# A change to a kernel

A Trainium2 kernel in raw Bass. Each change is traced through the code before it is run; then its result is given, and at the end why.

## The inputs

From the reference program:

~~~python
D_MODEL = 1024
BATCH = 1
SEQ = 256
DEPTH = 2
HEAD_DIM = 64
DSA_HEADS = 4
DSA_TOPK = 256
IDX_HEADS = 8
IDX_DIM = 32
FOX_HEADS = 6
NSA_HEADS = 6
NSA_KV_GROUPS = 2
NSA_HPG = NSA_HEADS // NSA_KV_GROUPS
NSA_CMP_LEN = 32
NSA_CMP_STRIDE = 16
NSA_SEL_BLOCK = 64
NSA_SEL_N = 16
NSA_WINDOW = 512
NSA_Q_BLOCK = 64
Q_BLOCK = 128
ROPE_THETA = 10000.0
LN_EPS = 1e-5
ALPHA = (2.0 * DEPTH) ** 0.25
BETA = (8.0 * DEPTH) ** -0.25
DSA_W = DSA_HEADS * HEAD_DIM
FOX_W = FOX_HEADS * HEAD_DIM
NSA_W = NSA_HEADS * HEAD_DIM
NSA_KV_W = NSA_KV_GROUPS * HEAD_DIM
MIX_W = DSA_W + FOX_W + NSA_W
IN_WIDTH = sum(w for _, w in IN_SPLITS)
MIX_WIDTH = D_MODEL
CONV_WIDTH = MIX_WIDTH // 2
CONV_GROUPS = 4
CONV_WIN = 31
DN_WIDTH = MIX_WIDTH - CONV_WIDTH
DN_HEADS = 4
DN_HEAD_DIM = DN_WIDTH // DN_HEADS
SHORT_CONV = 4
CHUNK = 64
D_FF_DENSE = 2816
N_EXPERTS = 8
TOP_K = 2
D_FF_EXPERT = 3584
N_DENSE = (DEPTH + 1) // 2
N_MOE = DEPTH // 2
DEEPNORM_ALPHA = (2 * DEPTH) ** 0.25
def setup_inputs(seed=0):
    out = dict(first_inputs(seed))
    for name, value in second_inputs(seed + 1).items():
        if name != "x":
            out[name + "_2"] = value
    return out
def setup_inputs(seed=0):
    import zlib
    import numpy as np
    out = dict(_drawn_inputs(seed))
    spreads = {}
    factors = {'b_ada': 8.0,
     'cmp_pe': 8.0,
     'ln_g': 2.718,
     'ln_b': 2.946,
     'conv_dw_b_2': 5.875,
     'conv_ln_g_2': 5.596,
     'conv_ln_b_2': 7.428,
     'out_norm_g_2': 8.0}
    for name, (base, spread) in spreads.items():
        noise = np.random.default_rng([zlib.crc32(name.encode()), seed]).standard_normal(out[name].shape)
        drawn = base * np.exp(spread * noise) if base else spread * noise
        out[name] = __import__('jax').numpy.asarray(drawn.astype(out[name].dtype))
    for name, factor in factors.items():
        out[name] = (out[name] * factor).astype(out[name].dtype)
    return out
~~~

## The kernel

This version passes the check below. Parts that the changes do not touch are left out, as marked.

~~~python
import math
from contextlib import ExitStack
import numpy as np
import concourse.bass as bass
from concourse import mybir
P = 128
D = 1024
T = 256
NT = T // P
KD = D // P
DEPTH = 2
HD = 64
# ... lines 13 to 16 left out
CMP_LEN, CMP_STRIDE = 32, 16
# ... lines 18 to 20 left out
LN_EPS = 1e-5
# ... lines 22 to 43 left out
CONV_WIN = 31
SHORT = 4
DH = 4
# ... lines 47 to 54 left out
FE_PART = 512
# ... lines 56 to 71 left out
        half = dim // 2
# ... lines 73 to 121 left out
    def add(self, name, bank, frees=1):
        self.fills[bank] += 1
        before = self.frees[bank]
        self.frees[bank] += frees
        self.of[name] = Job(bank, self.fills[bank], before, self.frees[bank])
# ... lines 127 to 157 left out
    def add(name, bank, frees=1):
        jobs.add((l, name), bank, frees)
# ... lines 160 to 197 left out
        for half in range(2):
# ... lines 199 to 202 left out
LAST_USE = {"ada0": "ada0", "ada1": "ada1", "ada2": "ada2", "ada3": "ada3", "ada4": "gb0", "ada5": "gb1",
            "idx_q": "ikw", "dsa_q": "dkv", "fox_v": "ff", "fox_q": "fq2", "fox_k": "fk2", "nsa_q": "nq2",
            "nsa_kc": "ks", "nsa_vs": "kwg", "cmp_w1": "ch", "gate0": "gt01", "gate1": "gt11",
            "wout0": "wo10", "wout1": "wo11"}
W_IN2 = [("c_gate", 512), ("c_val", 0), ("k", 1536), ("q", 1024), ("v", 2048), ("z", 2560)]
# ... lines 208 to 213 stand in the diff
NFF = D_FF // FF_PART
NDOWN = -(-KF // 4)
def plan_mixer(jobs, m):
    def add(name, bank, frees=1):
        jobs.add(("mix", m, name), bank, frees)
    for n in range(4):
# ... lines 220 to 248 stand in the diff
    for n in range(4):
        add(f"xT{n}", n)
# ... lines 251 to 256 left out
    def add(name, bank, frees=1):
        jobs.add(("moe", 0, name), bank, frees)
# ... lines 259 to 265 left out
def build(nc, A, out_dram):
# ... lines 267 to 269 left out
    AX = mybir.AxisListType.X
# ... lines 271 to 322 left out
    with ctx:
        def sb(name, shape, dtype=fp32):
            return place[0].enter_context(nc.sbuf_tensor(name, shape, dtype))
        place = [ctx]
        semaphores = {}
        def S(name):
            if name not in semaphores:
                semaphores[name] = ctx.enter_context(nc.semaphore(name))
            return semaphores[name]
# ... lines 332 to 334 left out
        uT = sb("uT", [P, KD, T])
# ... lines 336 to 376 left out
        mix = sb("mix", [P, NT, D])
# ... lines 378 to 395 left out
        cvec = sb("cvec", [P, 2, P])
        decay_in = sb("decay_in", [P, 2, DH])
        ong = sb("ong", [P, DK])
        hpad = sb("hpad", [P, 4, T + CONV_WIN - 1])
# ... lines 400 to 409 stand in the diff
        sz = sb("sz", [P, NT, 512])
        ktok = sb("ktok", [P, NT, 512])
        vnew = ktok
        kT = sb("kT", [P, DH, T])
        vb = sb("vb", [P, NT, 512])
        kdec = sb("kdec", [P, 512])
        decay = sb("decay", [P, NT, 512])
# ... lines 417 to 426 stand in the diff
        cstat, cmv = sb("cstat", [P, NT, 6]), sb("cmv", [P, NT, 4])
        osq, eps_col = sb("osq", [P, DK]), sb("eps_col", [P, 1])
# ... lines 429 to 464 left out
        def take(pe, job):
            if job.free_before:
                pe.wait_ge(bank_free[job.bank], job.free_before)
            return bank[job.bank]
        def filled(eng, job):
            eng.wait_ge(bank_full[job.bank], job.fill)
            return bank[job.bank]
        def weights(pe, name):
            n = load_at[name]
            pe.wait_ge(slot_loaded[n % RING], loaded[name])
            _, k, width, _ = loads[n]
            return ring[:, n % RING, 0:k * width].rearrange("p (k n) -> p k n", k=k)
# ... lines 477 to 497 left out
        def copied(eng, job):
            eng.wait_ge(bank_free[job.bank], job.free_after)
        def chain(eng, sem):
            count = [0]
            def link(ins):
                count[0] += 1
                ins.then_inc(sem, 1)
                eng.wait_ge(sem, count[0])
# ... lines 506 to 597 left out
        def _(pe):
# ... lines 599 to 613 left out
            def done(ins, j):
                ins.then_inc(bank_full[j.bank], 1)
# ... lines 616 to 676 left out
            for l in range(DEPTH):
# ... lines 678 to 790 left out
                def head_qk(kind, h):
# ... lines 792 to 797 left out
                    if kind == "cmp":
                        src = raw["nq01"][r, h // 2, :] if h < 4 else raw["nq2"][r, 0, :]
# ... lines 800 to 803 left out
                def scores(n):
# ... lines 805 to 820 left out
                    def add(o, w, m):
                        ins = mm(o, w, m, start=first[0], stop=False, skip_group_check=True)
                        first[0] = False
                        return ins
# ... lines 825 to 927 left out
            def transposes4(b, src):
                for h in range(4):
                    last = nc.tensor.transpose(b[:, h * P:(h + 1) * P], src(h), C("ident"))
                return last
            pe.wait_ge(S("const2_loaded"), 16)
            def mixer(m):
                q = DEPTH + 2 * m
                J = lambda name: jobs["mix", m, name]
# ... lines 936 to 953 stand in the diff
                n0, n1 = CONV_WIN * 4, SHORT * 12 + 12
# ... lines 955 to 958 left out
                for i in range(NT):
# ... lines 960 to 974 stand in the diff
                for i in range(NT):
                    mm(b[:, DH * i:DH * i + DH], C("tri_le"), sm["g"][:, i, 0:DH], start=True, stop=True)
                    last = mm(b[:, 8 + DH * i:8 + DH * i + DH], C("ones"), sm["g"][:, i, 0:DH], start=True, stop=True)
                done(last, j)
                for i in range(NT):
                    j = J(f"dm{i}")
                    b = take(pe, j)
                    for h in range(DH):
                        mm(b[:, hs_(h)], sm["g"][:, i, h:h + 1].broadcast_to([P, P]), C("tri_le"), start=(h == 0), stop=False,
# ... lines 984 to 989 stand in the diff
                for i in range(NT):
# ... lines 991 to 1008 stand in the diff
                    done(heads4(take(pe, j), lambda h: kT[:, h, tile(i)], lambda h: kT[:, h, tile(i)]), j)
# ... lines 1010 to 1015 stand in the diff
                    copied(pe, J(f"A{i}"))
                    done(transposes4(b, lambda h: Lw[:, i, hs_(h)]), j)
                for i in range(NT):
                    j = J(f"aT{i}")
# ... lines 1020 to 1037 stand in the diff
                        else:
                            copied(pe, J(f"D{i}.{s - 1}"))
                            copied(pe, J(f"E{i}.{s - 1}"))
                        j = J(f"Y{i}.{s}")
# ... lines 1042 to 1047 stand in the diff
                            j = J(f"D{i}.{s}")
# ... lines 1049 to 1054 stand in the diff
                done(heads4(take(pe, j), lambda h: XT[:, 0, hs_(h)], lambda h: vb[:, 0, hs_(h)]), j)
                copied(pe, J("vn0"))
# ... lines 1057 to 1070 left out
                done(heads4(take(pe, j), lambda h: XT[:, 1, hs_(h)], lambda h: vb[:, 1, hs_(h)]), j)
                copied(pe, J("vn1"))
# ... lines 1073 to 1092 stand in the diff
                for n in range(NFF):
                    hi, lo = ff_parts(n)
# ... lines 1095 to 1224 left out
        def _(act):
            link = chain(act, S("act_chain"))
            go = nc.scalar.activation
            def free(ins, j):
                ins.then_inc(bank_free[j.bank], 1)
            def copy(out, in_, scale=1.0):
                return go(out, in_, ACT.Copy, scale=scale)
            def norm_scale(q):
                for i in range(NT):
                    act.wait_ge(S("var_ready"), NT * q + i + 1)
                    go(lnmv[:, i, 2:3], lnmv[:, i, 1:2], ACT.Sqrt).then_inc(S("std_ready"), 1)
# ... lines 1236 to 1238 left out
            for l in range(DEPTH):
                for q in range(4):
                    copied(act, jobs[shift_scale_of(l, q)])
                for m in (1, 3):
                    j = jobs[l, f"xT{m}"]
                    b = filled(act, j)
                    for k in (2 * m, 2 * m + 1):
                        last = go(uT[:, k, :], b[:, (k % 2) * T:(k % 2 + 1) * T], ACT.Identity, bias=adac[:, k:k + 1],
                                  scale=adac[:, 8 + k:9 + k])
# ... lines 1248 to 1271 left out
                go(ff[:, 1, :], ff[:, 2, :], ACT.Ln, bias=1.0).then_inc(S("log1p_ready"), 1)
# ... lines 1273 to 1297 left out
                go(ch[:, 0, :, :], filled(act, j)[0:HD, 0:60], ACT.Exp, scale=-1.0).then_inc(S("ch_exp"), 1)
# ... lines 1299 to 1306 left out
                for n, (kind, i, heads, keys) in enumerate(GROUPS):
# ... lines 1308 to 1311 left out
                    if kind == "cmp":
                        copied(act, jobs[l, f"S{n}"])
                        go(p_sb[:, n % 2, 0:NHC], cmp_s[:, i, :, :], ACT.Exp).then_inc(S("cmp_p_ready"), 1)
# ... lines 1315 to 1318 left out
                    for m in range(len(heads)):
                        last = go(p_sb[:, n % 2, m * keys:(m + 1) * keys], b[:, m * keys:(m + 1) * keys], ACT.Exp,
                                  bias=stat[:, n % 4, 0, m:m + 1], accum_out=stat[:, n % 4, 1, m:m + 1])
                    free(last, j)
                gate_copy(3)
                for i in range(NT):
                    for c in range(2):
                        copied(act, jobs[l, f"gt{c}{i}"])
                    go(sg[:, i, :], sg[:, i, :], ACT.Silu).then_inc(S("gate_silu_done"), 1)
# ... lines 1328 to 1336 left out
            def mixer(m):
                q = DEPTH + 2 * m
                J = lambda name: jobs["mix", m, name]
                hs_ = lambda h: slice(h * P, (h + 1) * P)
                tile = lambda i: slice(i * P, (i + 1) * P)
                two = lambda a: a.rearrange("p (f t) -> p f t", f=2)
# ... lines 1343 to 1349 left out
                act.wait_ge(S("dt_ready"), m + 1)
                link(go(sm["za"][:, :, 0:DH], sm["z"][:, :, 0:DH], ACT.Abs))
# ... lines 1352 to 1372 stand in the diff
                for i in range(NT):
                    j = J(f"dm{i}")
                    b = filled(act, j)
                    for h in range(DH):
                        last = go(decay[:, i, hs_(h)], b[:, hs_(h)], ACT.Exp, bias=sm["ncum"][:, i, h:h + 1])
# ... lines 1378 to 1406 stand in the diff
                j = J("S1")
                free(copy(S1[:, :], filled(act, j)[:, :]), j)
# ... lines 1409 to 1421 left out
                        .then_inc(S("orms_ready"), 1)
                j = J("vn1")
# ... lines 1424 to 1429 stand in the diff
                norm_scale(q)
            def dense():
                J = lambda name: jobs["ffn", 0, name]
                def split_hi(m):
# ... lines 1434 to 1440 left out
                    for half in range(2):
                        copy(hi[:, half * k:(half + 1) * k, :], w[:, half * k:(half + 1) * k, :]).then_inc(S("ff_hi_ready"), 1)
# ... lines 1443 to 1445 left out
                for m in range(4):
                    j = J(f"xT{m}")
                    copy(u_hi[:, 2 * m:2 * m + 2, :], filled(act, j)[:, :]).then_inc(S("u_hi_ready"), 1)
                split_hi(1)
                for n in range(NFF):
# ... lines 1451 to 1457 left out
                    copy(h_hi[:, 2 * n:2 * n + 2, :], hs[:, n % 2, :].rearrange("p (f t) -> p f t", f=2)).then_inc(S("h_hi_ready"), 1)
# ... lines 1459 to 1461 left out
            def experts():
                copy_xT(("moe", 0))
                act.wait_ge(S("gap_ready"), 1)
                go(gates[:, :, 1], gates[:, :, 0], ACT.Exp).then_inc(S("gap_exp"), 1)
                go(long[:, 0, 0:1], gates[:, 0, 0:1], ACT.Silu).then_inc(S("silu_table"), 1)
# ... lines 1467 to 1469 left out
                with act.Fori(0, nitems) as n:
                    for p in range(NPIECE):
                        act.wait_ge(piece_loaded[p % MOE_RING], n * (16 * NPIECE // MOE_RING) + 16 * (p // MOE_RING + 1))
                        copy(piece_hi(p), piece_raw(p)).then_inc(S("hi_ready"), 1)
                        if p == 2:
                            act.wait_ge(S("picks_full"), n + 1)
                            copy(pickT[:, :, :], bank[6][:, 0:NT * P].rearrange("p (i s) -> p i s", i=NT)).then_inc(S("picks_copied"), 1)
                        q = (p - 4) // 4
                        if p % 4 == 0 and 0 <= q < NQ:
                            act.wait_ge(S("piece_used"), n * NPIECE + (4 * q + 2))
                            go(hse[:, q % 2, :], bank[2 * (q % 2)][:, :], ACT.Silu).then_inc(S("gate_silu"), 1)
# ... lines 1481 to 1487 left out
                    copy(ye[:, 512:D], bank[7][:, :]).then_inc(S("ye_copied"), 1)
# ... lines 1489 to 1494 left out
        def _(pool):
# ... lines 1496 to 1513 left out
            def mixer(m):
                J = lambda name: jobs["mix", m, name]
                pool.wait_ge(S("x_ready"), NT * (DEPTH + 2 * m))
# ... lines 1517 to 1536 stand in the diff
                        copied(pool, J(f"LT{i}"))
                        if s > 1:
# ... lines 1539 to 1548 left out
        def _(dve):
            link = chain(dve, S("dve_chain"))
            tt, ts, stt = nc.vector.tensor_tensor, nc.vector.tensor_scalar, nc.vector.scalar_tensor_tensor
            def free(ins, j):
                ins.then_inc(bank_free[j.bank], 1)
# ... lines 1554 to 1576 left out
            def norm(q, i, z):
                link(nc.vector.bn_aggr(lnmv[:, i, 0:2], lnst[:, i, :, :]))
                ts(lnmv[:, i, 1:2], lnmv[:, i, 1:2], LN_EPS, None, ALU.add).then_inc(S("var_ready"), 1)
# ... lines 1580 to 1583 left out
                stt(x[:, i, :], x[:, i, :], lnmv[:, i, 3:4], lnb[:, :], ALU.mult, ALU.add).then_inc(S("x_ready"), 1)
# ... lines 1585 to 1599 left out
            def shift_scale(l, q):
                j = jobs[shift_scale_of(l, q)]
                b = filled(dve, j)
                part = slice(4 * q, 4 * q + 4)
                at = 4 * q if l == 0 else 0
                free(stt(adac[:, part], b[:, at:at + 4], 0.0 if q < 2 else 1.0, vec_bada(l)[:, part], ALU.add, ALU.add), j)
            def ada_step(l, q, k, upto=KD):
# ... lines 1607 to 1610 left out
                ins = stt(w[:, 0, :], w[:, k, :], vec_c(k), w[:, 0, :], ALU.mult, ALU.add)
                if k < upto - 1:
                    link(ins)
                else:
                    ins.then_inc(S("ada_next" if l and q < 4 else "ada_summed"), 1)
# ... lines 1616 to 1624 left out
            for l in range(DEPTH):
# ... lines 1626 to 1666 left out
                for n, (i, heads) in enumerate(ISCORES):
# ... lines 1668 to 1671 left out
                    for m, h in enumerate(heads):
                        r = relu[:, n % 2, m * keys:(m + 1) * keys]
                        acc = isc[:, i, 0:keys]
                        if h == 0:
                            ins = ts(acc, r, iw[:, i, h:h + 1], None, ALU.mult)
                        else:
                            ins = stt(acc, r, iw[:, i, h:h + 1], acc, ALU.mult, ALU.add)
# ... lines 1679 to 1710 left out
                for v in range(2):
                    for g in range(NSA_GROUPS):
                        rows_g = slice(HD * g, HD * g + HD)
                        taps = b[rows_g, v * T:(v + 1) * T].rearrange("p (c r) -> p r c", r=CMP_STRIDE)
# ... lines 1715 to 1746 left out
                def row_max(n):
# ... lines 1748 to 1753 left out
                    ins = nc.vector.tensor_reduce(nmax, view, AX, ALU.max, negate=True)
                    ins.then_inc(S("max_ready"), 1)
# ... lines 1756 to 1808 left out
                for i in range(NT):
                    dve.wait_ge(S("gate_silu_done"), NT * l + i + 1)
                    tt(mix[:, i, :], mix[:, i, :], sg[:, i, :], ALU.mult).then_inc(S("mix_ready"), 1)
# ... lines 1812 to 1829 left out
            def mixer(m):
                q = DEPTH + 2 * m
                J = lambda name: jobs["mix", m, name]
                hs_ = lambda h: slice(h * P, (h + 1) * P)
                by_head = lambda a: a.rearrange("p (h d) -> p h d", h=DH)
                per_head = lambda a: a.unsqueeze(2).broadcast_to([P, DH, P])
# ... lines 1836 to 1855 left out
                copied(dve, J("c_val01"))
                copied(dve, J("c_val23"))
# ... lines 1858 to 1903 stand in the diff
                    j = J(f"kt{i}")
# ... lines 1905 to 1919 stand in the diff
                    b = filled(dve, j)
# ... lines 1921 to 1923 left out
                for i in range(NT):
# ... lines 1925 to 1930 stand in the diff
                    link(tt(by_head(X[:, i, :]), by_head(Lw[:, i, :]), all_heads(C("level0")), ALU.mult))
                    link(tt(by_head(X[:, i, :]), by_head(X[:, i, :]), all_heads(C("ident")), ALU.add))
                    copied(dve, J(f"LT{i}"))
                    link(tt(by_head(XT[:, i, :]), by_head(LT[:, i, :]), all_heads(const2[:, lv:lv + P]), ALU.mult))
# ... lines 1935 to 1953 stand in the diff
                                j = J(f"{name}{i}.{s}")
                                b = filled(dve, j)
# ... lines 1956 to 1967 stand in the diff
                j = J("o1")
                b = filled(dve, j)
                copied(dve, J("qS"))
                free(tt(o[:, 1, :], b[:, :], oi[:, :], ALU.add), j)
# ... lines 1972 to 1977 stand in the diff
                    else:
# ... lines 1979 to 1984 left out
                    tt(o[:, i, :], o[:, i, :], sz[:, i, :], ALU.mult).then_inc(S("delta_ready"), 1)
                residual(q, ("mix", m), "wo", z2)
            def dense():
                J = lambda name: jobs["ffn", 0, name]
                def split_lo(m):
# ... lines 1990 to 1992 left out
                    for half in range(2):
                        part = slice(half * k, (half + 1) * k)
                        dve.wait_ge(S("ff_hi_ready"), 2 * m + half + 1)
                        tt(lo[:, part, :], w[:, part, :], hi[:, part, :].bitcast(fp32), ALU.subtract).then_inc(S("ff_split"), 1)
                split_lo(0)
                for m in range(4):
                    j = J(f"xT{m}")
                    b = filled(dve, j)[:, :].rearrange("p (k t) -> p k t", k=2)
                    part = slice(2 * m, 2 * m + 2)
# ... lines 2002 to 2004 left out
                for n in range(NFF):
# ... lines 2006 to 2011 left out
                    part = slice(2 * n, 2 * n + 2)
# ... lines 2013 to 2017 left out
            def experts():
# ... lines 2019 to 2032 left out
                tt(gates[:, :, 0], best[:, :, 1], best[:, :, 0], ALU.subtract).then_inc(S("gap_ready"), 1)
# ... lines 2034 to 2068 left out
                def evacuate(count):
                    for half in range(2):
# ... lines 2071 to 2075 left out
                        tt(lo, b, hi.bitcast(fp32), ALU.subtract).then_inc(S("xe_ready"), 1)
                pick_tokens(0)
                for i in range(NT):
                    for c in range(2):
                        cs = slice(512 * c, 512 * c + 512)
                        ts(total[:, i, cs], x[:, i, cs], ALPHA, None, ALU.mult).then_inc(S("acc_added"), 1)
                evacuate(0)
                nitems = dve.value_load(items[0:1, 4 * NE:4 * NE + 1], min_val=NE, max_val=2 * NE - 1)
                with dve.Fori(0, nitems) as n:
                    for p in range(NPIECE):
                        dve.wait_ge(S("hi_ready"), n * NPIECE + (p + 1))
                        tt(piece_lo(p), piece_raw(p), piece_hi(p).bitcast(fp32), ALU.subtract).then_inc(S("lo_ready"), 1)
# ... lines 2088 to 2096 left out
                        if p % 4 == 3 and 0 <= q < NQ:
                            dve.wait_ge(S("he_hi_ready"), n * NQ + (q + 1))
                            part = slice(4 * q, 4 * q + 4)
# ... lines 2100 to 2117 left out
def kernel(**inputs):
# ... lines 2119 to 2124 left out
    for name in _INS:
        a = _np.ascontiguousarray(inputs[name])
        arrays[f"in_{name}_dram"] = a
        A[name] = nc.dram_tensor(f"in_{name}_dram", a.shape, _mybir.dt.from_np(a.dtype), kind="ExternalInput").ap()
    for name, a in (("const", _CONST), ("const2", _CONST2)):
        arrays[f"in_{name}_dram"] = a
        A[name] = nc.dram_tensor(f"in_{name}_dram", a.shape, _mybir.dt.float32, kind="ExternalInput").ap()
# ... lines 2132 to 2139 left out
~~~

## The check

Each version is built for the chip and then run in the instruction-level simulator with its race detector on. The run must end, and the outputs must be finite and agree with the reference within bounds. A version can fail by a data race, a semaphore race, a deadlock, NaN or inf, wrong values, a read of memory that it has not written, or a refusal by the build. The simulator fills memory that was never written with NaN and refuses most reads of bytes that still belong to an earlier tile.

## Change 1, to the kernel above

~~~diff
--- before.py
+++ after.py
@@ -208,6 +208,8 @@
 LOGITS2 = 3072
 MIX_SMALL = 9
 QKV = ["k", "q", "v"]
+Z_AFTER_Y = {2: 0, 3: 1, 4: 2, 5: 4, 6: 6}
+Z_AFTER_E = {4: 3, 5: 5, 6: 7}
 QKV_CHUNK = {"q": 0, "k": DH, "v": 2 * DH}
 LEVELS = 7
 FF_PART = 256
@@ -220,29 +222,23 @@
         add(f"xT{n}", n)
     add("c_gate01", 4); add("c_gate23", 5); add("c_val01", 6); add("c_val23", 7)
     add("vw", 0); add("ba", 1)
-    for n, name in enumerate(("k01", "k23", "q01", "q23", "v01", "v23")):
-        add(name, n + 2)
-    add("z0", 0); add("z1", 1)
-    add("gc", 2); add("dm0", 3); add("dm1", 4)
-    add("kt0", 6); add("kt1", 7); add("vt0", 0); add("vt1", 1)
-    add("ss", 5)
-    add("kn0", 2); add("kn1", 5)
-    add("A0", 6); add("A1", 7); add("at0", 3); add("at1", 4)
-    add("LT0", 0); add("LT1", 1); add("aT0", 2); add("aT1", 5)
-    add("ct0", 2); add("ct1", 5)
+    add("k01", 2); add("k23", 3); add("q01", 4); add("q23", 5)
+    add("gc", 0); add("dm0", 6); add("dm1", 7)
+    add("kt0", 2); add("kt1", 3); add("v01", 1); add("ss", 0)
+    add("kn0", 5); add("kn1", 0); add("v23", 4)
+    add("A0", 2); add("A1", 3); add("at0", 1); add("at1", 7)
+    add("LT0", 5); add("LT1", 0); add("aT0", 6); add("aT1", 7)
     for s in range(1, LEVELS):
-        if s == 3:
-            add("cb0", 2); add("cb1", 5)
         for name, b in (("Y0", 6), ("Y1", 7), ("D0", 0), ("E0", 3), ("D1", 1), ("E1", 4)):
             if s < LEVELS - 1 or name[0] != "D":
                 add(f"{name}.{s}", b)
-    add("vn0", 6); add("S1", 7); add("o0", 0)
-    add("kS", 1); add("qS", 3)
-    add("vn1", 5); add("o1", 6)
-    add("yd0", 7); add("yd1", 1)
-    for i in range(NT):
-        for c in range(2):
-            add(f"wo{i}{c}", [0, 3, 4, 2][2 * i + c])
+        if s == 1:
+            add("vt0", 2); add("vt1", 5)
+    add("z0", 2); add("z1", 5)
+    add("vn0", 6); add("S1", 7); add("o0", 3); add("kS", 4); add("qS", 6); add("vn1", 7); add("o1", 3)
+    add("ct0", 0); add("ct1", 1); add("cb0", 0); add("cb1", 1)
+    add("wo00", 2); add("wo01", 5); add("wo10", 0); add("wo11", 1)
+    add("yd0", 4); add("yd1", 6)
 def plan_dense(jobs):
     def add(name, bank, frees=1):
         jobs.add(("ffn", 0, name), bank, frees)
@@ -400,10 +396,9 @@
         cacc = sb("cacc", [P, 4, T])
         sig = sb("sig", [P, 4, T])
         cn = sig[:, :, :].rearrange("p f t -> p (f t)").rearrange("p (i n) -> p i n", i=NT)
-        ptap = sb("ptap", [P, 2, T])
         qkvpad = sb("qkvpad", [P, 12, T + SHORT - 1])
         over = qkvpad[:, :, :].rearrange("p f t -> p (f t)")
-        Lw, LT, attn = (over[:, 1024 * n:1024 * n + 1024].rearrange("p (i n) -> p i n", i=NT) for n in range(3))
+        Lw, LT, o = (over[:, 1024 * n:1024 * n + 1024].rearrange("p (i n) -> p i n", i=NT) for n in range(3))
         qkv = sb("qkv", [P, 12, T])
         sq = sb("sq", [P, 8, T])
         X, XT = (sq[:, 4 * n:4 * n + 4, :].rearrange("p f t -> p (f t)").rearrange("p (i n) -> p i n", i=NT) for n in range(2))
@@ -417,10 +412,10 @@
         attnT = sb("attnT", [P, NT, 512])
         lev = sb("lev", [P, 4, 512])
         NsT, Y = lev[:, 0:2, :], lev[:, 2:4, :]
+        attn = Y
         z2 = lev[:, :, :].rearrange("p a n -> p (a n)").rearrange("p (i n) -> p i n", i=NT)
         S1 = sb("S1", [P, 512])
         oi = Lw[:, 1, :]
-        o = attn
         sm = {n: sb(f"sm_{n}", [P, NT, 2 * DH]) for n in
               ("logit", "eb", "beta", "z", "za", "ze", "zl", "soft", "ea", "g", "ncum", "rest", "coef", "nbe",
                "ss", "norm", "rnorm", "rq", "osum", "orms", "orstd")}
@@ -936,18 +931,28 @@
                 hs_ = lambda h: slice(h * P, (h + 1) * P)
                 tile = lambda i: slice(i * P, (i + 1) * P)
                 transpose_x(("mix", m), q)
-                def project(name):
+                def project(name, half, f):
                     w = weights(pe, ("mix", m, name))
+                    j = J(f"{name}{2 * half}{2 * half + 1}")
+                    b = take(pe, j)
+                    a = (2 * half + f) * P
+                    for k in range(KD):
+                        last = mm(b[:, f * T:(f + 1) * T], w[:, k, a:a + P], uT[:, k, :], start=(k == 0), stop=(k == KD - 1))
+                    if f:
+                        done(last, j)
+                def project_z(part):
+                    i, k0 = part // 4, part % 4 * 2
+                    w = weights(pe, ("mix", m, "z"))
+                    j = J(f"z{i}")
+                    b = take(pe, j)
+                    for k in (k0, k0 + 1):
+                        last = mm(b[:, :], uT[:, k, tile(i)], w[:, k, :], start=(k == 0), stop=(k == KD - 1))
+                    if k0 == KD - 2:
+                        done(last, j)
+                for name in ("c_gate", "c_val"):
                     for half in range(2):
-                        j = J(f"{name}{2 * half}{2 * half + 1}")
-                        b = take(pe, j)
-                        for f in range(2):
-                            a = (2 * half + f) * P
-                            for k in range(KD):
-                                last = mm(b[:, f * T:(f + 1) * T], w[:, k, a:a + P], uT[:, k, :], start=(k == 0), stop=(k == KD - 1))
-                        done(last, j)
-                project("c_gate")
-                project("c_val")
+                        project(name, half, 0)
+                        project(name, half, 1)
                 pe.wait_ge(S("mix_small"), 16 * MIX_SMALL * (m + 1))
                 j = J("vw")
                 b = take(pe, j)
@@ -960,15 +965,10 @@
                     for k in range(KD):
                         last = mm(b[:, 8 * i:8 * i + 8], uT[:, k, tile(i)], wba[:, k, :], start=(k == 0), stop=(k == KD - 1))
                 done(last, j)
-                for name in QKV:
-                    project(name)
-                w = weights(pe, ("mix", m, "z"))
-                for i in range(NT):
-                    j = J(f"z{i}")
-                    b = take(pe, j)
-                    for k in range(KD):
-                        last = mm(b[:, :], uT[:, k, tile(i)], w[:, k, :], start=(k == 0), stop=(k == KD - 1))
-                    done(last, j)
+                for name in ("k", "q"):
+                    for half in range(2):
+                        project(name, half, 0)
+                        project(name, half, 1)
                 pe.wait_ge(S("g_ready"), m + 1)
                 j = J("gc")
                 b = take(pe, j)
@@ -984,6 +984,11 @@
                            skip_group_check=True)
                     done(mm(b[:, :].rearrange("p (h c) -> p h c", h=DH), C("ident"),
                             C("causal").unsqueeze(1).broadcast_to([P, DH, P]), start=False, stop=True, skip_group_check=True), j)
+                pe.wait_ge(S("qkv_silu"), 6 * m + 2)
+                for i in range(NT):
+                    j = J(f"kt{i}")
+                    done(transposes4(take(pe, j), lambda h: qkv[:, h, tile(i)]), j)
+                project("v", 0, 0)
                 pe.wait_ge(S("squares"), 4 * (m + 1))
                 j = J("ss")
                 b = take(pe, j)
@@ -991,18 +996,13 @@
                     for f in range(8):
                         last = mm(b[:, 8 * i + f:8 * i + f + 1], sq[:, f, tile(i)], C("ones")[:, 0:1], start=True, stop=True)
                 done(last, j)
-                for i in range(NT):
-                    j = J(f"kt{i}")
-                    done(transposes4(take(pe, j), lambda h: qkv[:, h, tile(i)]), j)
-                pe.wait_ge(S("qkv_silu"), 6 * (m + 1))
-                for i in range(NT):
-                    j = J(f"vt{i}")
-                    done(transposes4(take(pe, j), lambda h: qkv[:, 8 + h, tile(i)]), j)
+                project("v", 0, 1)
                 for i in range(NT):
                     j = J(f"kn{i}")
                     b = take(pe, j)
                     copied(pe, J(f"kt{i}"))
                     done(transposes4(b, lambda h: ktok[:, i, hs_(h)]), j)
+                project("v", 1, 0)
                 for i in range(NT):
                     copied(pe, J(f"kn{i}"))
                     j = J(f"A{i}")
@@ -1010,6 +1010,7 @@
                 for i in range(NT):
                     j = J(f"at{i}")
                     done(heads4(take(pe, j), lambda h: qkv[:, 4 + h, tile(i)], lambda h: kT[:, h, tile(i)]), j)
+                project("v", 1, 1)
                 for i in range(NT):
                     j = J(f"LT{i}")
                     b = take(pe, j)
@@ -1020,18 +1021,7 @@
                     b = take(pe, j)
                     copied(pe, J(f"at{i}"))
                     done(transposes4(b, lambda h: attn[:, i, hs_(h)]), j)
-                pe.wait_ge(S("conv_dve"), m + 1)
-                pe.wait_ge(S("conv_pool"), m + 1)
-                for i in range(NT):
-                    j = J(f"ct{i}")
-                    done(transposes4(take(pe, j), lambda f: cacc[:, f, tile(i)]), j)
                 for s in range(1, LEVELS):
-                    if s == 3:
-                        for i in range(NT):
-                            j = J(f"cb{i}")
-                            b = take(pe, j)
-                            copied(pe, J(f"ct{i}"))
-                            done(transposes4(b, lambda f: cn[:, i, hs_(f)]), j)
                     for i in range(NT):
                         if s == 1:
                             pe.wait_ge(S("x_first"), NT * m + i + 1)
@@ -1042,6 +1032,8 @@
                         b = take(pe, j)
                         pe.wait_ge(S("level_ready"), NT * ((LEVELS - 1) * m + s - 1) + i + 1)
                         done(heads4(b, lambda h: NsT[:, i, hs_(h)], lambda h: X[:, i, hs_(h)]), j)
+                    if s in Z_AFTER_Y:
+                        project_z(Z_AFTER_Y[s])
                     for i in range(NT):
                         copied(pe, J(f"Y{i}.{s}"))
                         if s < LEVELS - 1:
@@ -1049,6 +1041,13 @@
                             done(heads4(take(pe, j), lambda h: XT[:, i, hs_(h)], lambda h: Y[:, i, hs_(h)]), j)
                         j = J(f"E{i}.{s}")
                         done(heads4(take(pe, j), lambda h: Y[:, i, hs_(h)], lambda h: XT[:, i, hs_(h)]), j)
+                    if s == 1:
+                        pe.wait_ge(S("qkv_silu"), 6 * (m + 1))
+                        for i in range(NT):
+                            j = J(f"vt{i}")
+                            done(transposes4(take(pe, j), lambda h: qkv[:, 8 + h, tile(i)]), j)
+                    if s in Z_AFTER_E:
+                        project_z(Z_AFTER_E[s])
                 copied(pe, J(f"E0.{LEVELS - 1}"))
                 copied(pe, J("vt0"))
                 j = J("vn0")
@@ -1073,20 +1072,35 @@
                 copied(pe, J("aT1"))
                 j = J("o1")
                 done(heads4(take(pe, j), lambda h: attnT[:, 1, hs_(h)], lambda h: vnew[:, 1, hs_(h)]), j)
-                for i in range(NT):
-                    pe.wait_ge(S("delta_ready"), NT * m + i + 1)
-                    j = J(f"yd{i}")
-                    done(transposes4(take(pe, j), lambda h: o[:, i, hs_(h)]), j)
-                for i in range(NT):
-                    copied(pe, J(f"cb{i}"))
-                    copied(pe, J(f"yd{i}"))
+                pe.wait_ge(S("conv_done"), 4 * CONV_WIN * (m + 1))
+                for i in range(NT):
+                    j = J(f"ct{i}")
+                    done(transposes4(take(pe, j), lambda f: cacc[:, f, tile(i)]), j)
+                for i in range(NT):
+                    j = J(f"cb{i}")
+                    b = take(pe, j)
+                    copied(pe, J(f"ct{i}"))
+                    done(transposes4(b, lambda f: cn[:, i, hs_(f)]), j)
+                def mix_out(i, half):
                     for c in range(2):
                         w = weights(pe, ("mix", m, f"w_out{c}"))
                         j = J(f"wo{i}{c}")
                         b = take(pe, j)
-                        for k in range(KD):
+                        for k in range(4 * half, 4 * half + 4):
                             last = mm(b[:, :], uT[:, k, tile(i)], w[:, k, :], start=(k == 0), stop=(k == KD - 1))
-                        done(last, j)
+                        if half:
+                            done(last, j)
+                for i in range(NT):
+                    copied(pe, J(f"cb{i}"))
+                for i in range(NT):
+                    mix_out(i, 0)
+                for i in range(NT):
+                    pe.wait_ge(S("delta_ready"), NT * m + i + 1)
+                    j = J(f"yd{i}")
+                    done(transposes4(take(pe, j), lambda h: o[:, i, hs_(h)]), j)
+                for i in range(NT):
+                    copied(pe, J(f"yd{i}"))
+                    mix_out(i, 1)
             def dense():
                 J = lambda name: jobs["ffn", 0, name]
                 transpose_x(("ffn", 0), DEPTH + 1, wait_copies=False)
@@ -1352,21 +1366,25 @@
                 link(go(sm["ze"][:, :, 0:DH], sm["za"][:, :, 0:DH], ACT.Exp, scale=-1.0))
                 go(sm["zl"][:, :, 0:DH], sm["ze"][:, :, 0:DH], ACT.Ln, bias=1.0).then_inc(S("soft_ready"), 1)
                 act.wait_ge(S("pads_ready"), m + 1)
-                for n, name in enumerate(QKV):
-                    for half in range(2):
-                        j = J(f"{name}{2 * half}{2 * half + 1}")
-                        f = 4 * n + 2 * half
-                        free(copy(qkvpad[:, f:f + 2, SHORT - 1:], two(filled(act, j)[:, :])), j)
-                for n in range(6):
+                def to_pad(n):
+                    name, half = QKV[n // 2], n % 2
+                    j = J(f"{name}{2 * half}{2 * half + 1}")
+                    free(copy(qkvpad[:, 2 * n:2 * n + 2, SHORT - 1:], two(filled(act, j)[:, :])), j)
+                def silu(n):
                     act.wait_ge(S("short_done"), 6 * m + n + 1)
                     part = qkv[:, 2 * n:2 * n + 2, :]
                     go(part, part, ACT.Silu).then_inc(S("qkv_silu"), 1)
                     if n < 4:
                         act.wait_ge(S("qkv_silu"), 6 * m + n + 1)
                         go(sq[:, 2 * n:2 * n + 2, :], part, ACT.Square).then_inc(S("squares"), 1)
-                for i in range(NT):
-                    j = J(f"z{i}")
-                    free(go(sz[:, i, :], filled(act, j)[:, :], ACT.Silu), j)
+                to_pad(0)
+                to_pad(1)
+                silu(0)
+                to_pad(2)
+                silu(1)
+                to_pad(3)
+                silu(2)
+                silu(3)
                 copied(act, J("gc"))
                 go(sm["coef"][:, 0, 0:DH], sm["rest"][:, 0, 0:DH], ACT.Exp, scale=-1.0)
                 go(sm["coef"][:, 1, 0:DH], sm["ncum"][:, 1, 0:DH], ACT.Exp).then_inc(S("coef_ready"), 1)
@@ -1378,29 +1396,27 @@
                     free(last, j)
                 copied(act, J("ss"))
                 go(sm["norm"][:, :, :], sm["ss"][:, :, :], ACT.Sqrt).then_inc(S("norm_ready"), 1)
+                to_pad(4)
                 for i in range(NT):
                     j = J(f"kn{i}")
                     free(copy(kT[:, :, tile(i)], filled(act, j)[:, :].rearrange("p (h t) -> p h t", h=DH)), j)
+                to_pad(5)
                 for name, dst in (("LT", LT), ("aT", attnT)):
                     for i in range(NT):
                         j = J(f"{name}{i}")
                         free(copy(dst[:, i, :], filled(act, j)[:, :]), j)
+                silu(4)
+                silu(5)
+                def z_silu(i):
+                    j = J(f"z{i}")
+                    free(go(sz[:, i, :], filled(act, j)[:, :], ACT.Silu), j)
                 for s in range(1, LEVELS):
-                    if s == 2:
-                        for i in range(NT):
-                            act.wait_ge(S("cvar_ready"), NT * m + i + 1)
-                            go(cmv[:, i, 2:3], cmv[:, i, 1:2], ACT.Sqrt).then_inc(S("cstd_ready"), 1)
-                    if s == 4:
-                        for i in range(NT):
-                            j = J(f"cb{i}")
-                            b = filled(act, j)
-                            for f in range(4):
-                                last = go(uT[:, f, tile(i)], b[:, hs_(f)], ACT.Silu, scale=cvec[:, 1, 52 + f:53 + f],
-                                          bias=cvec[:, 1, 56 + f:57 + f])
-                            free(last, j)
+                    if s == 5:
+                        z_silu(0)
                     for i in range(NT):
                         j = J(f"Y{i}.{s}")
                         free(copy(Y[:, i, :], filled(act, j)[:, :]), j)
+                z_silu(1)
                 j = J("vn0")
                 act.wait_ge(S("kdec_ready"), m + 1)
                 free(copy(vnew[:, 0, :], filled(act, j)[:, :]), j)
@@ -1424,6 +1440,16 @@
                 free(copy(vnew[:, 1, :], filled(act, j)[:, :]), j)
                 rms(0)
                 rms(1)
+                for i in range(NT):
+                    act.wait_ge(S("cvar_ready"), NT * m + i + 1)
+                    go(cmv[:, i, 2:3], cmv[:, i, 1:2], ACT.Sqrt).then_inc(S("cstd_ready"), 1)
+                for i in range(NT):
+                    j = J(f"cb{i}")
+                    b = filled(act, j)
+                    for f in range(4):
+                        last = go(uT[:, f, tile(i)], b[:, hs_(f)], ACT.Silu, scale=cvec[:, 1, 52 + f:53 + f],
+                                  bias=cvec[:, 1, 56 + f:57 + f])
+                    free(last, j)
                 for i in range(NT):
                     j = J(f"yd{i}")
                     free(copy(uT[:, 4:8, tile(i)], filled(act, j)[:, :].rearrange("p (f t) -> p f t", f=4)), j)
@@ -1517,20 +1543,6 @@
                 nc.gpsimd.memset(eps_col[:, :], RMS_EPS)
                 nc.gpsimd.memset(hpad[:, :, 0:CONV_WIN - 1], 0.0)
                 nc.gpsimd.memset(qkvpad[:, :, 0:SHORT - 1], 0.0).then_inc(S("pads_ready"), 1)
-                f = 3
-                copied(pool, J("vw"))
-                pool.wait_ge(S("pads_ready"), m + 1)
-                copied(pool, J("c_val23"))
-                acc = cacc[:, f, :]
-                link(nc.gpsimd.tensor_scalar(acc, hpad[:, f, 0:T], cvec[:, 0, f:f + 1], cvec[:, 1, 48 + f:49 + f],
-                                             ALU.mult, ALU.add))
-                for t in range(1, CONV_WIN):
-                    link(nc.gpsimd.tensor_scalar(ptap[:, t % 2, :], hpad[:, f, t:t + T], cvec[:, 0, 4 * t + f:4 * t + f + 1], None,
-                                                 ALU.mult))
-                    ins = nc.gpsimd.tensor_tensor(acc, acc, ptap[:, t % 2, :], ALU.add)
-                    if t < CONV_WIN - 1:
-                        link(ins)
-                ins.then_inc(S("conv_pool"), 1)
                 for s in range(1, LEVELS):
                     a = CONST_AT["levels"][0] + s * P
                     for i in range(NT):
@@ -1858,46 +1870,50 @@
                 dve.wait_ge(S("pads_ready"), m + 1)
                 taken = [0]
                 def taps(n):
-                    for t in range(taken[0], min(taken[0] + n, CONV_WIN)):
-                        for f in range(3):
+                    for t in range(taken[0], taken[0] + n):
+                        for f in range(4):
                             src, w = hpad[:, f, t:t + T], cvec[:, 0, 4 * t + f:4 * t + f + 1]
                             if t == 0:
                                 ins = ts(cacc[:, f, :], src, w, cvec[:, 1, 48 + f:49 + f], ALU.mult, ALU.add)
                             else:
+                                dve.wait_ge(S("conv_done"), 4 * CONV_WIN * m + 4 * (t - 1) + f + 1)
                                 ins = stt(cacc[:, f, :], src, w, cacc[:, f, :], ALU.mult, ALU.add)
-                        if t < CONV_WIN - 1:
+                            ins.then_inc(S("conv_done"), 1)
+                    taken[0] += n
+                def short(n):
+                    name, half = QKV[n // 2], n % 2
+                    copied(dve, J(f"{name}{2 * half}{2 * half + 1}"))
+                    for t in range(SHORT):
+                        for f in range(2 * n, 2 * n + 2):
+                            w = 12 * t + QKV_CHUNK[name] + f - 4 * (n // 2)
+                            src, tap = qkvpad[:, f, t:t + T], cvec[:, 1, w:w + 1]
+                            if t == 0:
+                                ins = ts(qkv[:, f, :], src, tap, None, ALU.mult)
+                            else:
+                                ins = stt(qkv[:, f, :], src, tap, qkv[:, f, :], ALU.mult, ALU.add)
+                        if t < SHORT - 1:
                             link(ins)
-                        else:
-                            ins.then_inc(S("conv_dve"), 1)
-                    taken[0] += n
-                taps(9)
-                for n, name in enumerate(QKV):
-                    for half in range(2):
-                        copied(dve, J(f"{name}{2 * half}{2 * half + 1}"))
-                        for t in range(SHORT):
-                            for f in range(4 * n + 2 * half, 4 * n + 2 * half + 2):
-                                w = 12 * t + QKV_CHUNK[name] + f - 4 * n
-                                src, tap = qkvpad[:, f, t:t + T], cvec[:, 1, w:w + 1]
-                                if t == 0:
-                                    ins = ts(qkv[:, f, :], src, tap, None, ALU.mult)
-                                else:
-                                    ins = stt(qkv[:, f, :], src, tap, qkv[:, f, :], ALU.mult, ALU.add)
-                            if t < SHORT - 1:
-                                link(ins)
-                        ins.then_inc(S("short_done"), 1)
-                    taps(8)
+                    ins.then_inc(S("short_done"), 1)
+                taps(2)
                 dve.wait_ge(S("soft_ready"), m + 1)
                 link(ts(sm["eb"][:, :, 0:DH], sm["eb"][:, :, 0:DH], 1.0, None, ALU.add))
                 link(nc.vector.reciprocal(sm["beta"][:, :, 0:DH], sm["eb"][:, :, 0:DH]))
                 link(stt(sm["soft"][:, :, 0:DH], sm["z"][:, :, 0:DH], 0.0, sm["zl"][:, :, 0:DH], ALU.max, ALU.add))
                 tt(sm["g"][:, :, 0:DH], sm["soft"][:, :, 0:DH], sm["ea"][:, 0:1, 0:DH].broadcast_to([P, NT, DH]), ALU.mult)\
                     .then_inc(S("g_ready"), 1)
+                taps(2)
+                for n in range(4):
+                    short(n)
+                    if n < 3:
+                        taps(2)
                 j = J("gc")
                 b = filled(dve, j)
                 link(ts(sm["ncum"][:, :, 0:DH], b[:, 0:8].rearrange("p (i h) -> p i h", i=NT), -1.0, None, ALU.mult))
                 free(tt(sm["rest"][:, 0, 0:DH], b[:, 8:12], sm["ncum"][:, 0, 0:DH], ALU.add), j)
+                taps(2)
                 j = J("ss")
                 free(ts(sm["ss"][:, :, :], filled(dve, j)[:, 0:16].rearrange("p (i n) -> p i n", i=NT), L2_EPS, None, ALU.add), j)
+                taps(1)
                 dve.wait_ge(S("norm_ready"), m + 1)
                 link(nc.vector.reciprocal(sm["rnorm"][:, :, :], sm["norm"][:, :, :]))
                 for i in range(NT):
@@ -1905,15 +1921,12 @@
                     b = filled(dve, j)
                     free(tt(by_head(ktok[:, i, :]), by_head(b[:, :]), per_head(sm["rnorm"][:, i, 0:DH]), ALU.mult), j)
                 link(ts(sm["rq"][:, :, 0:DH], sm["rnorm"][:, :, DH:], DK ** -0.5, None, ALU.mult))
-                for i in range(NT):
-                    j = J(f"vt{i}")
-                    b = filled(dve, j)
-                    free(tt(by_head(vb[:, i, :]), by_head(b[:, :]), per_head(sm["beta"][:, i, 0:DH]), ALU.mult), j)
                 dve.wait_ge(S("coef_ready"), m + 1)
                 copied(dve, J("kt0"))
                 tt(by_head(kdec[:, :]), by_head(ktok[:, 0, :]), per_head(sm["coef"][:, 0, 0:DH]), ALU.mult)\
                     .then_inc(S("kdec_ready"), 1)
                 link(stt(sm["nbe"][:, 1, 0:DH], sm["beta"][:, 1, 0:DH], -1.0, sm["coef"][:, 1, 0:DH], ALU.mult, ALU.mult))
+                short(4)
                 for i in range(NT):
                     copied(dve, J(f"dm{i}"))
                     j = J(f"A{i}")
@@ -1925,6 +1938,7 @@
                     j = J(f"at{i}")
                     b = filled(dve, j)
                     free(tt(attn[:, i, :], b[:, :], decay[:, i, :], ALU.mult), j)
+                short(5)
                 lv = CONST_AT["levels"][0]
                 for i in range(NT):
                     copied(dve, J(f"A{i}"))
@@ -1935,19 +1949,7 @@
                     tt(by_head(XT[:, i, :]), by_head(XT[:, i, :]), all_heads(C("ident")), ALU.add).then_inc(S("x_first"), 1)
                 dve.wait_ge(S("x_first"), NT * (m + 1))
                 for s in range(1, LEVELS):
-                    if s == 1:
-                        for i in range(NT):
-                            b = filled(dve, J(f"ct{i}"))
-                            link(nc.vector.bn_stats(cstat[:, i, :], b[:, :]))
-                            link(nc.vector.bn_aggr(cmv[:, i, 0:2], cstat[:, i, :]))
-                            ts(cmv[:, i, 1:2], cmv[:, i, 1:2], LN_EPS, None, ALU.add).then_inc(S("cvar_ready"), 1)
-                    if s == 2:
-                        for i in range(NT):
-                            dve.wait_ge(S("cstd_ready"), NT * m + i + 1)
-                            link(nc.vector.reciprocal(cmv[:, i, 3:4], cmv[:, i, 2:3]))
-                            j = J(f"ct{i}")
-                            b = filled(dve, j)
-                            free(ts(cn[:, i, :], b[:, :], cmv[:, i, 0:1], cmv[:, i, 3:4], ALU.subtract, ALU.mult), j)
+                    taps(2)
                     for i in range(NT):
                         for name, dst in (("D", X), ("E", XT)):
                             if s < LEVELS - 1 or name == "E":
@@ -1956,12 +1958,19 @@
                                 if s > 1:
                                     copied(dve, J(f"{name}{i}.{s - 1}"))
                                 free(tt(dst[:, i, :], dst[:, i, :], b[:, :], ALU.add), j)
+                    if s == 1:
+                        for i in range(NT):
+                            j = J(f"vt{i}")
+                            b = filled(dve, j)
+                            free(tt(by_head(vb[:, i, :]), by_head(b[:, :]), per_head(sm["beta"][:, i, 0:DH]), ALU.mult), j)
+                taps(2)
                 j = J("kS")
                 b = filled(dve, j)
                 copied(dve, J("vt1"))
                 for h in range(DH):
                     last = stt(vb[:, 1, hs_(h)], b[:, hs_(h)], sm["nbe"][:, 1, h:h + 1], vb[:, 1, hs_(h)], ALU.mult, ALU.add)
                 free(last, j)
+                taps(CONV_WIN - taken[0])
                 j = J("o0")
                 b = filled(dve, j)
                 free(tt(by_head(o[:, 0, :]), by_head(b[:, :]), per_head(sm["rq"][:, 0, 0:DH]), ALU.mult), j)
@@ -1972,6 +1981,17 @@
                 copied(dve, j)
                 tt(by_head(o[:, 1, :]), by_head(o[:, 1, :]), per_head(sm["rq"][:, 1, 0:DH]), ALU.mult)\
                     .then_inc(S("o1_ready"), 1)
+                for i in range(NT):
+                    b = filled(dve, J(f"ct{i}"))
+                    link(nc.vector.bn_stats(cstat[:, i, :], b[:, :]))
+                    link(nc.vector.bn_aggr(cmv[:, i, 0:2], cstat[:, i, :]))
+                    ts(cmv[:, i, 1:2], cmv[:, i, 1:2], LN_EPS, None, ALU.add).then_inc(S("cvar_ready"), 1)
+                for i in range(NT):
+                    dve.wait_ge(S("cstd_ready"), NT * m + i + 1)
+                    link(nc.vector.reciprocal(cmv[:, i, 3:4], cmv[:, i, 2:3]))
+                    j = J(f"ct{i}")
+                    b = filled(dve, j)
+                    free(ts(cn[:, i, :], b[:, :], cmv[:, i, 0:1], cmv[:, i, 3:4], ALU.subtract, ALU.mult), j)
                 for i in range(NT):
                     if i == 0:
                         copied(dve, J("o0"))
~~~

### Trace

1. Hunks in order.
- Constants: `Z_AFTER_Y`, `Z_AFTER_E` place eight z parts.
- Constants aside, `plan_mixer`: new banks and order for most jobs from `k01` to `yd1` outside the levels.
- Buffers: `ptap` goes; the third slice of `over` (qkvpad) becomes `o`; `attn = Y`, i.e. `lev[:, 2:4, :]`.
- PE: `project` split by half and f; `project_z` added; kt, v, vt, z, ct, cb moved; `mix_out` split in two halves of k; waits on `conv_dve`/`conv_pool` replaced by `conv_done`.
- ACT: `to_pad`, `silu`, `z_silu` interleaved; cvar and cb work moved after `rms(1)`.
- Pool: tap loop for f=3 removed.
- DVE: `taps` covers f 0..3 with `conv_done`; `short(n)`; vt after level 1; ct statistics after o1.

2. Bank order. Does each bank's plan order equal PE's issue order?
- Bank 0: xT0, vw, gc, ss, kn1, LT1, D0.1..D0.5, ct0, cb0, wo10. PE issues in that order.
- Bank 1: ba, v01, at0, aside from xT1, then D1.*, ct1, cb1, wo11. Matches.
- Bank 2: k01, kt0, A0, vt0, z0, wo00. Bank 3: k23, kt1, A1, E0.*, o0, o1. Bank 4: c_gate01, q01, v23, E1.*, kS, yd0.
- Bank 5: c_gate23, q23, kn0, LT0, vt1, z1, wo01. Bank 6: c_val01, dm0, aT0, Y0.*, vn0, qS, yd1. Bank 7: c_val23, dm1, at1, aT1, Y1.*, S1, vn1.
- PE lines between vn0 and vn1 are partly left out, but they are unchanged and the plan keeps vn0, S1, o0, kS, qS, vn1, o1 in the old relative order. Each `take` waits for `free_before`, so frees from different engines on one bank are ordered. The step closes.

3. Split accumulation. z order: s=2 part 0, s=3 part 1, s=4 parts 2 and 3, s=5 parts 4 and 5, s=6 parts 6 and 7. Parts 0..3 give i=0 with k 0..7; `start` holds only at k=0, `done` at k0=6. Could another start clear the open sum? The Trainium skill's PSUM page says a first matmul clears bits over its bank and quadrants. Between parts, only banks 6, 7, 0, 1, 3, 4 are written, while z0 has bank 2 and z1 bank 5. The `mix_out` sums sit in banks 2, 5, 0, 1 while yd uses 4 and 6. v01's f=0 group is stopped before f=1 starts, and ss between them is in bank 0. No clash.

4. Does uT change under the late readers? Writers are `go(uT[:, f, tile(i)], b...` after `filled(act, cb)` and the yd copy to `uT[:, 4:8]`. cb is issued by PE after z part 7 and all v parts, so its fill follows them on the same in-order matmul stream. `mix_out(i, 0)` reads k 0..3 after `copied(pe, J(f"cb{i}"))` for both i; `mix_out(i, 1)` reads k 4..7 after `copied(pe, J(f"yd{i}"))`. Every read follows its writer.

5. Overlay of qkvpad: row 259, 12 chunks. Lw covers elements 0..1023 (chunks 0..3), LT 1024..2047 (3..7), o 2048..3071 (7..11). Chunk 8 starts at 2072.
- Lw is written by DVE at A, after `short(0)` and `short(1)` read chunks 0..3.
- LT is written by ACT after `silu(3)` waited `short_done` 6m+4, so `short(3)` has finished reading chunk 7.
- `to_pad(4)`, `to_pad(5)` and `short(4)`, `short(5)` touch 2072 and above, apart from Lw and LT.
- o is first written at o0, long after `short(5)`. This is why attn had to leave that slice: at is written before `short(5)`.

6. Does `attn = Y` get overwritten early? DVE writes attn at `at{i}`. PE reads it at aT, after `copied(pe, J(f"at{i}"))`. ACT writes Y only in `copy(Y[:, i, :], filled(act, j))`, after it has filled and freed aT0 and aT1 itself. So the transposes are complete. NsT is `lev[:, 0:2]`, disjoint. z2 spans lev but is used in the residual, after everything.

7. Taps. Count: 2, 2, then 3×2 makes 10; 2 and 1 make 13; six levels of 2 make 25; 2 makes 27; the remainder is 4, ending at t=30. Increment number for (t, f) is 4t+f+1 within a mixer. Tap (1,0) waits for 1, which is (0,0); tap (15,2) waits for 59, which is (14,2); tap (30,3) waits for 120, which is (29,3). Only DVE increments, and the end value is 124 per mixer, equal to PE's wait `4 * CONV_WIN * (m + 1)`. f=3 reads `hpad[:, 3]`, ready by `copied(dve, J("c_val23"))` and the wait on `pads_ready`, and columns of cvec in the same tensor the other chunks use. The cvec wait itself is in left-out lines.

8. Shorts and silus. Chunks f = 2n, 2n+1; for n=3, q: w = 12t+0+f-4, f 6..7 gives 2..3, as before. kt needs k only and waits `qkv_silu` 6m+2. at needs q: PE waited `squares` 4(m+1) earlier, and the fourth square follows `silu(3)`. vt waits 6(m+1), i.e. `silu(5)`. A silu before its short is stopped by `short_done`. Operands stay legal: no new GpSimd access to PSUM, and the DVE ops are the forms used before.

9. Deadlock in the middle. Could ACT at `to_pad(4)` hold up someone? ACT order: dm, wait ss, sqrt, to_pad(4), kn, to_pad(5), LT, aT, silu(4), silu(5). PE order: kt, v00, ss, v01 finished, kn, v10, A, at, v11, LT, aT. PE's at0 needs bank 1 freed by `to_pad(4)`, which needs v01 only. kn needs kt freed by DVE, which needs `norm_ready`, already passed. DVE's `short(4)` needs `to_pad(4)`; its A and at follow PE; `short(5)` needs `to_pad(5)`, which needs v23 (after at, with no need of DVE's `short(5)`). `silu(5)` needs `short(5)`, placed before x_first. No cycle.

10. Level loop. s=1: PE issues Y, D, E, vt; DVE takes D, E then vt and frees banks 2 and 5. s=2: after Y, PE's z part 0 waits vt0's free, which DVE reaches with only s=1 fills. s=5: ACT's `z_silu(0)` needs z0, finished at s=4. After s=6 ACT's `z_silu(1)` needs part 7, issued before vn0. `copied(dve, J("vt1"))` at kS and `copied(pe, J("vt0"))` at vn0 still find vb written.

11. Tail. DVE finishes the taps before o0, so PE's ct wait after o1 is met. DVE takes ct0 and ct1, increments cvar_ready, and waits `cstd_ready`. ACT reaches that Sqrt only after `rms(0)` and `rms(1)`. Would rms need DVE work that now stands behind this wait? rms's body is mostly left out. The printed part ends in `orms_ready`, and `o1_ready` is raised by DVE before the ct block; o0 and o1 are both written by then. If rms needs only o, it runs and the cycle does not arise. Nothing printed makes rms wait for the later `delta` loop. ct0 shares bank 0 with cb0, whose take and `copied(pe, ct)` follow DVE's free of ct. sz is written by z_silu earlier on ACT than `orms_ready`.

12. Removed waits. Pool lost its waits on vw and c_val23 along with the loop that needed them; its level loop still has `copied(pool, J(f"LT{i}"))`. ptap and the conv_dve/conv_pool names have no printed use left. Weights: v and z are read in load order, and each finishing fill (v23, z1) follows its last matmul.

13. Weighing. No printed line shows a fault. The riskiest new access is attn in Y, closed by ACT's own fills of aT0 and aT1 before Y0.1; the weakest point is the unseen rms body in step 11. The forecast is a pass.

Verdict before the run: it passes the check (chance of passing: 86 in 100).

### Result

The version passed the check. It also gave the right result on a Trainium2 chip.

## Why change 1 passed

A near version failed with a data race:

~~~text
RaceCondition: Single-core race (core 0)
WRITE(qkvpad) without proper synchronization with prior op READ(qkvpad) which is DVE instruction #685, but this WRITE is only synchronized with DVE instructions through #684.
Prior Instruction I-8952 : DVE TensorScalarPtr wait:S[dve_chain]>=306 out=[dt.float32@qkv_set+2048:[[3072, 128], [1, 256]]] in=[dt.float32@qkvpad_set+2075:[[3108, 128], [1, 256]], dt.float32@cvec_set+172:[[256, 128], [1, 1]], dt.float32@qkv_set+2048:[[3072, 128], [1, 256]]] op0=AluOpType.mult reverse0=False op1=AluOpType.add reverse1=False apply_transpose=False is_tensor_scalar_addr=False is_scalar_tensor_tensor=True is_tensor_tensor_scan=False negate_second_output=False 
[cut]
~~~

From that version to this one:

~~~diff
--- before.py
+++ after.py
@@ -399,5 +399,5 @@
         qkvpad = sb("qkvpad", [P, 12, T + SHORT - 1])
         over = qkvpad[:, :, :].rearrange("p f t -> p (f t)")
-        Lw, LT, attn = (over[:, 1024 * n:1024 * n + 1024].rearrange("p (i n) -> p i n", i=NT) for n in range(3))
+        Lw, LT, o = (over[:, 1024 * n:1024 * n + 1024].rearrange("p (i n) -> p i n", i=NT) for n in range(3))
         qkv = sb("qkv", [P, 12, T])
         sq = sb("sq", [P, 8, T])
@@ -413,8 +413,8 @@
         lev = sb("lev", [P, 4, 512])
         NsT, Y = lev[:, 0:2, :], lev[:, 2:4, :]
+        attn = Y
         z2 = lev[:, :, :].rearrange("p a n -> p (a n)").rearrange("p (i n) -> p i n", i=NT)
         S1 = sb("S1", [P, 512])
         oi = Lw[:, 1, :]
-        o = attn
         sm = {n: sb(f"sm_{n}", [P, NT, 2 * DH]) for n in
               ("logit", "eb", "beta", "z", "za", "ze", "zl", "soft", "ea", "g", "ncum", "rest", "coef", "nbe",
~~~

The likeliest place to break was the storage shared with `qkvpad`. The third 1024-element slice of `over` is 2048 to 3071, and rows are 259 long, so it covers the end of chunk 7 and chunks 8 to 11. The change moves v's work: `short(4)` now stands just before the A and at blocks, and `short(5)` after them.

The near version kept `attn` in that slice. Its message shows a read at `qkvpad_set+2075` into `qkv_set+2048`: 2075 is 8 × 259 + 3, so this is chunk 8 at tap 3 in `short(4)`. The last tap is not linked, and the write was synchronized only through #684, while the read is #685. The writing instruction is cut off, but the two versions differ only in where `attn` lies, so it is `tt(attn[:, i, :], b[:, :], decay[:, i, :], ALU.mult)`, and of its two halves only i = 0, covering 2048 to 2559, meets chunk 8.

`attn = Y` moves that write into `lev`, and only `o` takes the slice. `o[:, 0, :]` is written after DVE has filled `vt0` and `vt1`, whose transposes wait for `qkv_silu` 6(m+1), hence for all six shorts. Y itself is rewritten only after ACT has filled `aT0` and `aT1`. In the earlier kernel all shorts preceded `attn`, with linked DVE work between. The rule comes from the message, for a write after a read; the Trainium skill's VectorE page states only the neighbouring case, that the DRAIN does not make a same-engine read-after-write safe.

The trace in hindsight. The forecast was right. Step 5 decided it: it placed `o` against chunks 7 to 11 and saw that `attn` had to leave the slice. Its stated reason, "at is written before `short(5)`", is true; the near message shows an earlier collision, with `short(4)` at chunk 8. Step 6 closes the new home in Y. The counts hold: 10, 13, 25, 27 and 4 more taps reach 31, and 124 increments per mixer. Step 11 rested on the left-out body of `rms`, step 7 on a left-out wait for `cvec`, and step 2 on left-out PE lines; the pass settles those doubts for the simulator, and the right result on a chip was reported separately. Step 3 left out the split filling of `v23` in bank 4; A and at use banks 2, 3, 1 and 7.

To carry over. When a change moves readers of a buffer later, recompute the element ranges of every view laid over that buffer, and find a wait that covers the last moved read that each view overlaps, or an explicit drain, between that read and the first write through that view, on the same engine too.
